# A change to a kernel

A Trainium2 kernel in Tile. Each change is traced through the code before it is run; then its result is given, and at the end why.

## The inputs

From the reference program:

~~~python
D_MODEL = 1024
BATCH = 1
SEQ = 128
DEPTH = 2
DEC_BATCH = 1
DEC_SEQ = 1024
PAST_LEN = 128
GRID_W = 64
HEAD_DIM = 64
N_ATT_HEADS = 4
ATT_WIDTH = N_ATT_HEADS * 2 * HEAD_DIM
N_FOURIER_GROUPS = 4
FOURIER_GROUP_DIM = 64
FOURIER_WIDTH = N_FOURIER_GROUPS * FOURIER_GROUP_DIM
N_GMLP_HEADS = 4
GMLP_HEAD_DIM = 64
GMLP_WIDTH = N_GMLP_HEADS * GMLP_HEAD_DIM
CHUNK = 128
MIX_WIDTH = ATT_WIDTH + FOURIER_WIDTH + GMLP_WIDTH
IN_WIDTH = 4 * ATT_WIDTH + 2 * FOURIER_WIDTH + 3 * GMLP_WIDTH
ROPE_THETA = 10000.0
DEEPNORM_ALPHA = (2.0 * DEPTH) ** 0.25
DEEPNORM_BETA = (8.0 * DEPTH) ** -0.25
LN_EPS = 1e-5
RMS_EPS = 1e-5
BLOCK_Q = 128
kernel_name = 'hybrid_diffattn_fnet_gmlp_flow_step'
_drawn_inputs = setup_inputs
def setup_inputs(seed: int = 0) -> dict:
    key = jax.random.key(seed)
    ks = jax.random.split(key, 20)
    f32 = jnp.float32
    def nrm(k, shape, s):
        return jax.random.normal(k, shape, f32) * s
    return {
        'x_prompt': nrm(ks[0], (BATCH, SEQ, D_MODEL), 1.0),
        'x_sample': nrm(ks[1], (DEC_BATCH, DEC_SEQ, D_MODEL), 1.0),
        'c': nrm(ks[2], (DEC_BATCH, D_MODEL), 1.0),
        'cache_k': nrm(ks[3], (DEC_BATCH, DEPTH, N_ATT_HEADS, PAST_LEN, 2 * HEAD_DIM), 1.0),
        'cache_v': nrm(ks[4], (DEC_BATCH, DEPTH, N_ATT_HEADS, PAST_LEN, 2 * HEAD_DIM), 1.0),
        'c_ctx': nrm(ks[5], (D_MODEL,), 1.0),
        'w_ada': nrm(ks[6], (DEPTH, D_MODEL, 3 * D_MODEL), D_MODEL ** -0.5),
        'b_ada': nrm(ks[7], (DEPTH, 3 * D_MODEL), 0.02),
        'w_in': nrm(ks[8], (DEPTH, D_MODEL, IN_WIDTH), D_MODEL ** -0.5),
        'w_out': nrm(ks[9], (DEPTH, MIX_WIDTH, D_MODEL), DEEPNORM_BETA * MIX_WIDTH ** -0.5),
        'lam_q1': nrm(ks[10], (DEPTH, HEAD_DIM), 0.1),
        'lam_k1': nrm(ks[11], (DEPTH, HEAD_DIM), 0.1),
        'lam_q2': nrm(ks[12], (DEPTH, HEAD_DIM), 0.1),
        'lam_k2': nrm(ks[13], (DEPTH, HEAD_DIM), 0.1),
        'subln_w': 1.0 + nrm(ks[14], (DEPTH, 2 * HEAD_DIM), 0.02),
        'fourier_w': nrm(ks[15], (DEPTH, N_FOURIER_GROUPS, FOURIER_GROUP_DIM, FOURIER_GROUP_DIM), FOURIER_GROUP_DIM ** -0.5),
        'gmlp_ws': nrm(ks[16], (DEPTH, N_GMLP_HEADS, CHUNK, CHUNK), CHUNK ** -0.5),
        'gmlp_bs': nrm(ks[17], (DEPTH, N_GMLP_HEADS, CHUNK), 0.02),
        'ln_g': 1.0 + nrm(ks[18], (DEPTH, D_MODEL), 0.02),
        'ln_b': nrm(ks[19], (DEPTH, D_MODEL), 0.02),
    }
def setup_inputs(seed=0):
    import zlib
    import numpy as np
    out = dict(_drawn_inputs(seed))
    spreads = {}
    factors = {'cache_k': 6.319,
     'cache_v': 5.984,
     'lam_q1': 8.0,
     'lam_k1': 8.0,
     'lam_q2': 5.034,
     'lam_k2': 4.164,
     'subln_w': 8.0,
     'gmlp_bs': 8.0}
    for name, (base, spread) in spreads.items():
        noise = np.random.default_rng([zlib.crc32(name.encode()), seed]).standard_normal(out[name].shape)
        drawn = base * np.exp(spread * noise) if base else spread * noise
        out[name] = __import__('jax').numpy.asarray(drawn.astype(out[name].dtype))
    for name, factor in factors.items():
        out[name] = (out[name] * factor).astype(out[name].dtype)
    return out
~~~

## The kernel

This version passes the check below. Parts that the changes do not touch are left out, as marked.

~~~python
import math
from contextlib import ExitStack
import numpy as np
import concourse.bass as bass
import concourse.tile as tile
from concourse import mybir
from concourse._compat import with_exitstack
F32 = mybir.dt.float32
F32R = mybir.dt.float32r
AF = mybir.ActivationFunctionType
ALU = mybir.AluOpType
AX = mybir.AxisListType
D = 1024
L = 2
H = 4
SEQ_S = 1024
SEQ_P = 128
NT = 9
TOK = 1152
CH = 384
KT = 8
ALPHA = (2.0 * L) ** 0.25
LN_EPS = 1e-5
RMS_EPS = 1e-5
LAM_INIT = [0.8 - 0.6 * math.exp(-0.3 * l) for l in range(L)]
SWAP = [k ^ 16 for k in range(32)]
PACE = 2
SHARE = [0.75, 1.25, 1, 1]
EARLY, LATE = 200, 0
MODS_POOL = (1, 4, 7)
MHEAD = 2
MFILL = 450
TAIL = 4
START_X = (1, 2, 0, 1, 1, 1, 1, 2)
START_W = (0, 0, 1, 2, 0, 0, 0, 0)
H_POOL = ()
AFF = 3
NACT = ()
NEARLY = 6
FILL = [1600, 1500, 1500, 2950]
U_Q, U_K, U_V, U_G, U_F, U_GF, U_U, U_VM, U_GM = 0, 4, 8, 12, 16, 18, 20, 22, 24
X_TAGS = {"wr": ("wraw", "woraw", "wada", "tabr", "mr", "ba"), "z": ("zz", "sh", "gt", "vT", "gmt", "gmg", "fot", "vs", "bd", "pqp", "ws", "kc", "vc", "Pp", "modacc"), "Q": ("Q", "bdr", "wsr", "h32"),
          "sq": ("sq", "wft", "dftp", "msq", "bds", "cb")}
X_BUFS = {"wr": 2, "z": 3, "Q": 2, "sq": 3, "X": 2}
X_TAGS = {n: t for t, names in X_TAGS.items() for n in names}
def f(ap):
    return ap.bitcast(F32)
@with_exitstack
def backbone_step(ctx, tc, xs, xp, cT, w_ada, b_ada, w_in, w_out, ckT, cv, lamv, wf, wsT, bsT,
                  ln_g, ln_b, cst, rope, dft, y_s, y_p, new_k, new_v):
    nc = tc.nc
    pe, dve, act, pool, sp = nc.tensor, nc.vector, nc.scalar, nc.gpsimd, nc.sync
    cp = ctx.enter_context(tc.tile_pool(name="cp", bufs=1))
    hp = ctx.enter_context(tc.tile_pool(name="hp", bufs=1))
    wp = ctx.enter_context(tc.tile_pool(name="wp", bufs=3))
    bp = ctx.enter_context(tc.tile_pool(name="bp", bufs=1))
    st = ctx.enter_context(tc.tile_pool(name="st", bufs=4))
    ps = ctx.enter_context(tc.tile_pool(name="ps", bufs=1, space=bass.MemoryType.PSUM))
    dr = ctx.enter_context(tc.tile_pool(name="dr", bufs=1, space=bass.MemoryType.DRAM))
    def psS(shape=(128, 3, 512), name="S"):
        return ps.tile(list(shape), F32, name=name, tag="S", bufs=2)
    def psM(shape=(128, 512), name="mm"):
        return ps.tile(list(shape), F32, name=name, tag="mm", bufs=2)
    def tW(shape, name="w", dt=F32R):
        return wp.tile(list(shape), dt, name=name, tag="W", bufs=3)
    def tX(shape, name="x", dt=F32):
        tag = X_TAGS.get(name, "X")
        return wp.tile(list(shape), dt, name=name, tag=tag, bufs=X_BUFS[tag])
    def tB(tag, shape, name, dt=F32R):
        return bp.tile(list(shape), dt, name=name, tag=tag, bufs=2)
    def tR(shape=(128, TOK), name="r", dt=F32):
        return bp.tile(list(shape), dt, name=name, tag="R", bufs=3)
    def tP(shape=(128, TOK), name="p", dt=F32):
        return bp.tile(list(shape), dt, name=name, tag="P", bufs=3)
    def tA(shape=(128, 2, NT, 256), name="a", dt=F32R):
        return bp.tile(list(shape), dt, name=name, tag="A", bufs=1)
    def small(shape, name, bufs=3, dt=F32):
        return st.tile(list(shape), dt, name=name, tag=name, bufs=bufs)
    cs = cp.tile([128, 256], F32, name="cs")
    sp.dma_start(cs, cst[:, 0:256])
    ident, onesm = cs[:, 0:128], cs[:, 128:256]
    rp = cp.tile([128, 2, SEQ_S], F32, name="rp")
    epsr = cp.tile([128, 1], F32, name="epsr")
    halfn = cp.tile([128, 1], F32, name="halfn")
    dve.memset(epsr, RMS_EPS)
    dve.memset(halfn, -0.5)
    sel2 = cp.tile([128, 2, 2], F32, name="sel2")
    dve.memset(sel2, 0.0)
    for c in range(2):
        dve.memset(sel2[:, c, c:c + 1], 1.0)
    csil = cp.tile([128, KT, 2], F32, name="csil")
    cb = tX([128, 34], "cb")
    modT = [cp.tile([128, 2, KT, 2], F32, name=f"modT{l}") for l in range(L)]
    gate_d = dr.tile([L, 2, D], F32, name="gate_d")
    x1_d = [dr.tile([128, D], F32, name=f"x1_{t}") for t in range(NT)]
    mix_d = [dr.tile([128, NT, 6, 128], F32, name=f"mix_{l}") for l in range(L)]
    neglam = cp.tile([128, L], F32, name="neglam")
    subs = cp.tile([128, L], F32, name="subs")
    qlo = [cp.tile([128, 2, 128], F32R, name=f"qlo{i}") for i in range(2)]
    qps = [cp.tile([128, 2, 128], F32, name=f"qp{i}") for i in range(2)]
    for t in qlo + qps:
        pool.memset(t if t.dtype == F32 else f(t), 0.0)
    def silu_c():
        sp.dma_start(cb, cT)
        c_in = cb[:, 0:16]
        e = tX([128, KT * 2], "gt")
        t = act.activation(e, c_in, AF.Tanh, scale=0.5)
        with tc.issue_after(t.ins):
            act.preload_act_table_set("natural_log_exp_and_others")
        dve.tensor_scalar(e, e, 0.5, 0.5, op0=ALU.mult, op1=ALU.add)
        c2 = csil.rearrange("p k c -> p (k c)")
        dve.tensor_tensor(c2, c_in, e, op=ALU.mult)
    def small_consts():
        lt = tB("K", [128, 512], "lamt", F32)
        sp.dma_start(lt, lamv.partition_broadcast(128))
        pr = tB("V", [128, 256], "lamp", F32)
        dve.tensor_tensor(pr, lt[:, 0:256], lt[:, 256:512], op=ALU.mult)
        s = tX([128, 4], "gt")
        dve.tensor_reduce(s, pr.rearrange("p (a d) -> p a d", a=4), axis=AX.X, op=ALU.add)
        act.activation(s, s, AF.Exp)
        for l in range(L):
            dve.scalar_tensor_tensor(neglam[:, l:l + 1], s[:, L + l:L + l + 1], -LAM_INIT[l], s[:, l:l + 1],
                                     op0=ALU.add, op1=ALU.subtract)
            dve.tensor_scalar(subs[:, l:l + 1], cb[:, 32 + l:33 + l], -0.5 * (1.0 - LAM_INIT[l]), None, op0=ALU.mult)
    def mods_bias(l, part):
        ba = tX([2, D], "ba")
        sp.dma_start(ba, b_ada[l, part * D:(part + 1) * D].partition_broadcast(2))
        return ba
    def mods_finish(l, part, acc, ba):
        for n in range(2):
            dve.tensor_tensor(ba[:, n * 512:(n + 1) * 512], acc[n], ba[:, n * 512:(n + 1) * 512], op=ALU.add)
        if part == 2:
            sp.dma_start(gate_d[l], ba)
            return
        pt = psM((128, KT, 2), "modt")
        for kt in range(KT):
            pe.transpose(pt[:, kt, :], ba[:, kt * 128:(kt + 1) * 128], ident[0:2, 0:2])
        if part == 1:
            dve.tensor_scalar(modT[l][:, 1], pt, 1.0, None, op0=ALU.add)
        else:
            dve.tensor_copy(modT[l][:, 0], pt)
    def mods(l, part):
        acc = [tX([128, D], "macc") for _ in range(2)]
        for kt in range(KT):
            w = tX([128, D], "wada")
            sp.dma_start(w, w_ada[l, kt * 128:(kt + 1) * 128, part * D:(part + 1) * D])
            for c in range(2):
                k = csil[:, kt, c:c + 1]
                if kt == 0:
                    dve.tensor_scalar(acc[c], w, k, None, op0=ALU.mult)
                elif c == 1 and kt in MODS_POOL:
                    act.activation(w, w, AF.Copy, scale=k)
                    pool.tensor_tensor(acc[c], acc[c], w, op=ALU.add)
                else:
                    dve.scalar_tensor_tensor(acc[c], w, k, acc[c], op0=ALU.mult, op1=ALU.add)
            yield 1000
        ba = mods_bias(l, part)
        mres = psS((2, 2, 512), "mres")
        for n in range(2):
            for c in range(2):
                pe.matmul(mres[:, n], lhsT=sel2[:, c], rhs=acc[c][:, n * 512:(n + 1) * 512], start=c == 0, stop=c == 1)
        mods_finish(l, part, [mres[:, n] for n in range(2)], ba)
        yield 1000
    def norm_stats(src, parts=2):
        bs = small([128, 4, 6], "bns", 2)[:, :parts]
        for i in range(parts):
            dve.bn_stats(bs[:, i], src[:, i * D // parts:(i + 1) * D // parts])
        mv = small([128, 2], "mv")
        dve.bn_aggr(mv, bs)
        rs = small([128, 2], "rs")
        dve.tensor_scalar(rs[:, 0:1], mv[:, 1:2], LN_EPS, None, op0=ALU.add)
        pool.tensor_tensor(rs[:, 1:2], rs[:, 0:1], halfn, op=ALU.pow)
        return mv[:, 0:1], rs[:, 1:2]
    def normalize(dst, src, on_act=False):
        mu, rstd = norm_stats(src)
        if on_act:
            nb = small([128, 1], "nb")
            dve.scalar_tensor_tensor(nb, mu, -1.0, rstd, op0=ALU.mult, op1=ALU.mult)
            act.activation(dst, src, AF.Identity, bias=nb, scale=rstd)
        else:
            dve.tensor_scalar(dst, src, mu, rstd, op0=ALU.subtract, op1=ALU.mult)
    x68 = []
    def load_x0(t):
        if t in (5, 6, 8):
            if t == 6:
                x68.append(tB("K", (128, 2, D), "x0", F32))
            xn = tX((128, D), "x0") if t == 5 else x68[0][:, t // 8]
        else:
            xn = (tR if t % 2 else tP)((128, D), "x0")
        sp.dma_start(xn, xp if t == 8 else xs[t * 128:(t + 1) * 128])
        return xn
    Hc = {}
    def new_h(c):
        Hc[c] = hp.tile([128, 2, KT, CH], F32R, name=f"H{c}", tag=f"H{c}", bufs=1)
    def make_h(l, t, xn):
        cnd = 1 if t == 8 else 0
        c, o = t // 3, (t % 3) * 128
        for half in range(2):
# ... lines 199 to 213 left out
            pool.tensor_tensor(lo, h32, f(hi), op=ALU.subtract)
    def make_h_pair(l, c, kp, xs3, h32):
        if c == 1 and kp % 2 == 0:
            pts = [psM((128, CH), "xt") for _ in range(2)]
# ... lines 218 to 236 left out
    def start(proj):
        raw = [hp.tile([128, 3, KT, 256], F32, name="wa", tag=f"H{c}", bufs=1) for c in (1, 2)]
# ... lines 239 to 244 left out
        def project(q):
            for kt in (2 * q, 2 * q + 1):
                for i in range(3):
                    for n, (a, b) in enumerate(((0, 0), (0, 1), (1, 0))):
                        pe.matmul(z[:, i, :CH], lhsT=proj.w[i][:, a, kt, :], rhs=Hc[0][:, b, kt, :],
                                  start=kt == 0 and n == 0, stop=kt == KT - 1 and n == 2)
# ... lines 251 to 297 left out
        for kp in range(4):
            make_h_pair(0, 2, kp, xn[6:9], h2[:, kp % 2])
    def load_unit(l, u, hi, lo, eng=pool, name="wraw"):
        raw = tX([128, KT, 128], name)
        sp.dma_start(raw, w_in[l, u].rearrange("p (k m) -> p k m", k=KT))
        act.activation(hi, raw, AF.Copy)
        eng.tensor_tensor(lo, raw, f(hi), op=ALU.subtract)
    def load_w128(l, u, name="wraw"):
        w = tW([128, 2, KT, 128], "w128")
        load_unit(l, u, w[:, 0], w[:, 1], name=name)
        return w
    def load_w256(l, u):
        whi, wlo = tW([128, KT, 256], "whi"), tW([128, KT, 256], "wlo")
        for j in range(2):
            load_unit(l, u + j, whi[:, :, j * 128:(j + 1) * 128], wlo[:, :, j * 128:(j + 1) * 128], dve if j else pool)
        return whi, wlo
    def mm_dims(w, c, late=None):
        z = psM((128, CH), "z")
        n = 0
        for kt in range(KT):
            for a, b in ((0, 0), (0, 1), (1, 0)):
                pe.matmul(z, lhsT=w[:, a, kt, :], rhs=Hc[c][:, b, kt, :], start=n == 0, stop=n == 23)
                n += 1
            if kt == 3 and late:
                late()
            yield 486
        return z
    def mm_tok(w, ts):
        z = psM((128, len(ts), 256), "zt")
        for i, t in enumerate(ts):
            c, o = t // 3, (t % 3) * 128
            n = 0
            for kt in range(KT):
                for a in range(2):
                    pe.matmul(z[:, i, :], lhsT=Hc[c][:, a, kt, o:o + 128],
                              rhs=w[0][:, kt, :], start=n == 0, stop=False)
                    n += 1
                yield 218
            for kt in range(KT):
                pe.matmul(z[:, i, :], lhsT=Hc[c][:, 0, kt, o:o + 128],
                          rhs=w[1][:, kt, :], start=False, stop=kt == KT - 1)
                if kt % 2:
                    yield 218
        return z
    def silu_to(dst, z, tmp):
        act.activation(tmp, z, AF.Exp, scale=-1.0)
        act.activation(tmp, tmp, AF.Ln, bias=1.0)
        act.activation(tmp, tmp, AF.Exp, scale=-1.0)
        dve.tensor_tensor(dst, z, tmp, op=ALU.mult)
    def rotate(z, c, scale, dst, prompt):
        n = CH if c < 2 else 256
        zz = tX([128, CH], "zz")
        sh = tX([128, CH], "sh")
        act.activation(zz, z, AF.Copy, scale=scale)
# ... lines 352 to 361 left out
    def split_k(K, sl, src):
        for m, a, b in ((0, 0, 64), (1, 64, 0)):
            act.activation(K[a:a + 64, m, sl], src[a:a + 64], AF.Copy)
            pool.tensor_tensor(K[b:b + 64, m, sl], src[a:a + 64], f(K[a:a + 64, m, sl]), op=ALU.subtract)
    res = {}
    class KUnit:
        def __init__(self, l, h):
            self.u = (l, U_K + h)
            self.l, self.h = l, h
        def begin(self):
            K = self.K = tB("K", [128, 2, TOK], "K")
            kp = self.kp = small([128, 128], "kp", 2)
            kc = tX([128, 128], "kc")
            sp.dma_start(kc, ckT[self.l, self.h])
            split_k(K, slice(SEQ_S, TOK), kc)
            res["k", self.l, self.h] = K, kp
        def chunk(self, c, z):
            r = rotate(z, c, 1.0, None, [(self.kp, slice(0, 128))])
            split_k(self.K, slice(c * CH, c * CH + r.shape[1]), r)
            if c == 2:
                sp.dma_start(new_k[self.l, self.h], self.kp)
    class QUnit:
        def __init__(self, l, h):
            self.u = (l, U_Q + h)
            self.key = ("q", l, h)
        def begin(self):
            self.r, self.p = tR(name="qr"), qps[self.key[2] % 2]
            res[self.key] = self.r, self.p
        def chunk(self, c, z):
            halves = [slice(64 * m, 64 * m + 64) for m in range(2)]
            rotate(z, c, 0.125, self.r, [(self.p[r, m], r) for m, r in enumerate(halves)])
    class VUnit:
        def __init__(self, l, h):
            self.u = (l, U_V + h)
            self.l, self.h = l, h
        def begin(self):
            V = self.V = tB("V", [128, 2, NT, 128], "V")
            self.vp = small([128, 128], "vp", 2)
            vc = tX([128, 128], "vc")
            sp.dma_start(vc, cv[self.l, self.h])
            act.activation(V[:, 0, 8], vc, AF.Copy)
            pool.tensor_tensor(V[:, 1, 8], vc, f(V[:, 0, 8]), op=ALU.subtract)
            res["v", self.l, self.h] = V, self.vp
        def chunk(self, c, z):
            vT = tX([128, CH], "vT")
            act.activation(vT, z, AF.Copy)
            return lambda: self.turn(c, vT)
        def turn(self, c, vT):
            V = self.V
            pt = psM((128, 3, 128), "vt")
            for j in range(3):
                pe.transpose(pt[:, j], vT[:, j * 128:(j + 1) * 128], ident)
            n = 3 if c < 2 else 2
            sl = slice(3 * c, 3 * c + n)
            act.activation(V[:, 0, sl], pt[:, :n], AF.Copy)
            if c == 2:
                act.activation(self.vp, pt[:, 2], AF.Copy)
                sp.dma_start(new_v[self.l, self.h], self.vp)
            dve.tensor_tensor(V[:, 1, sl], pt[:, :n], f(V[:, 0, sl]), op=ALU.subtract)
    class GUnit:
        def __init__(self, l, u, key):
            self.u = (l, u)
            self.key = key
        def begin(self):
            self.gs = res[self.key] = tR(name="gs")
        def chunk(self, c, z):
            silu_to(self.gs[:, c * CH:(c + 1) * CH], z, tX([128, CH], "gt"))
    finished = set()
    class Units:
        def __init__(self, units):
            self.units, self.w, self.loaded = units, {}, 0
        def load_to(self, i, name="wraw"):
            while self.loaded <= min(i, len(self.units) - 1):
                self.w[self.loaded] = load_w128(*self.units[self.loaded].u, name)
                self.loaded += 1
        def gen(self, which, together=False, chunks=(0, 1, 2)):
            late = None
            for g in ([which] if together else [[i] for i in which]):
                self.load_to(g[-1])
                if chunks[0] == 0:
                    for i in g:
                        self.units[i].begin()
                for c in chunks:
                    for i in g:
                        z = yield from mm_dims(self.w[i], c, late)
                        with tc.high_priority(offset=LATE):
                            late = self.units[i].chunk(c, z)
                        if c == chunks[0] and i == g[0]:
                            self.load_to(g[-1] + 1)
                        yield 0
                for i in g if chunks[-1] == 2 else ():
                    del self.w[i]
                    finished.add(self.units[i].u)
            if late:
                late()
    class Stream:
        def __init__(self, *gens):
            self.gens, self.debt = list(gens), 0.0
        def fill(self, ns):
            self.debt += ns
            while self.gens and self.debt > 0:
                try:
                    self.debt -= next(self.gens[0])
                except StopIteration:
                    self.gens.pop(0)
            if not self.gens:
                self.debt = 0.0
        def until(self, *units):
            while self.gens and not finished.issuperset(units):
                self.debt = 0.0
                self.fill(1)
        def drain(self):
            self.fill(float("inf"))
            self.debt = 0.0
    def softmax_diff(l, p1, p2, zz, name):
        rz = small([128, 2], "rz")
        dve.reciprocal(rz, zz)
        pool.tensor_scalar(p2, p2, rz[:, 1:2], neglam[:, l:l + 1], op0=ALU.mult, op1=ALU.mult)
        return dve.scalar_tensor_tensor(p1, p1, rz[:, 0:1], p2, op0=ALU.mult, op1=ALU.add)
    def square_o(o, n):
        sq = tX([128, 256], "sq")
        act.activation(sq[:, :n], o, AF.Square)
        return sq
    def finish_o(l, o, ms, sq, n, gs, sl):
        pe.matmul(ms, lhsT=onesm, rhs=sq[:, :n], start=True, stop=True)
        dve.scalar_tensor_tensor(gs[:, sl], o, subs[:, l:l + 1], gs[:, sl], op0=ALU.mult, op1=ALU.mult)
        m = tX([128, 256], "msq")[:, :n]
        act.activation(m, ms, AF.Identity, bias=epsr)
        act.activation(sq[:, :n], m, AF.Ln)
        act.activation(sq[:, :n], sq[:, :n], AF.Exp, scale=-0.5)
        pool.tensor_tensor(m, m, sq[:, :n], op=ALU.mult)
        pool.tensor_tensor(m, m, sq[:, :n], op=ALU.mult)
        pool.tensor_tensor(gs[:, sl], gs[:, sl], sq[:, :n], op=ALU.mult)
        dve.scalar_tensor_tensor(gs[:, sl], m, 3.0, gs[:, sl], op0=ALU.subtract, op1=ALU.mult)
    class Head:
        def __init__(self, l, h):
            self.l, self.h = l, h
            (self.K, self.kp), (self.qr, self.qp) = (res.pop((n, l, h)) for n in "kq")
        def begin_values(self):
            (self.V, self.vp), self.gs = (res.pop((n, self.l, self.h)) for n in "vg")
        def pack(self, p):
            qr, qs = self.qr, slice(p * 256, p * 256 + 256)
            Q = self.Q = tX([128, 2, 256], "Q", F32R)
            act.activation(Q[0:64, 0], qr[0:64, qs], AF.Copy)
            act.activation(Q[64:128, 0], qr[0:64, qs], AF.Copy)
            act.activation(Q[64:128, 1], qr[64:128, qs], AF.Copy)
            act.activation(Q[0:64, 1], qr[64:128, qs], AF.Copy)
            return Q
        def low(self, i, Q):
            ql = slice((i % 2) * 128, (i % 2) * 128 + 128)
            for m in range(2):
                r = slice(64 * m, 64 * m + 64)
                pool.tensor_tensor(qlo[i % 2][r, m], self.qr[r, i * 128:(i + 1) * 128], f(Q[r, m, ql]), op=ALU.subtract)
        def score(self, Q, i, m, zz):
            S, K = psS(), self.K
            ql = slice((i % 2) * 128, (i % 2) * 128 + 128)
            for e, q in enumerate((Q[:, m, ql], qlo[i % 2][:, m])):
                for n in range(3):
                    pe.matmul(S[:, n, :CH], lhsT=q, rhs=K[:, m, n * CH:(n + 1) * CH], start=e == 0, stop=e == 1)
            nm = small([128, 1], "nm", 4)
            dve.tensor_reduce(nm, S[:, :, :CH], axis=AX.XY, op=ALU.max, negate=True)
            P = tP(name="P")
            act.activation(P.rearrange("p (c k) -> p c k", c=3), S[:, :, :CH], AF.Exp, bias=nm,
                           accum_out=zz[:, m:m + 1])
            return P
        def transpose(self, i, a):
            if i % 2 == 0:
                self.A = tA()
            T = psS((128, 3, 4, 128), "T")
            ql = slice((i % 2) * 128, (i % 2) * 128 + 128)
            for kt in range(NT):
                pe.transpose(T[:, kt // 3, kt % 3, :], a[:, kt * 128:(kt + 1) * 128], ident)
            hi = self.A[:, 0, :, ql].rearrange("p (c k) q -> p c k q", c=3)
            lo = self.A[:, 1, :, ql].rearrange("p (c k) q -> p c k q", c=3)
            act.activation(hi, T[:, :, 0:3], AF.Copy)
            dve.tensor_tensor(lo, T[:, :, 0:3], f(hi), op=ALU.subtract)
        def values(self, p):
            pv = psS((128, 2, 256), "pv")
            for kt in range(NT):
                for e, (a, b) in enumerate(((0, 0), (0, 1), (1, 0))):
                    pe.matmul(pv[:, 0, :], lhsT=self.V[:, a, kt, :], rhs=self.A[:, b, kt, :],
                              start=kt == 0 and e == 0, stop=kt == 8 and e == 2)
            sq = square_o(pv[:, 0], 256)
            return lambda: finish_o(self.l, pv[:, 0], pv[:, 1], sq, 256, self.gs, slice(p * 256, (p + 1) * 256))
        def store(self):
            sp.dma_start(mix_d[self.l][:, :, self.h, :], self.gs.rearrange("p (t k) -> p t k", t=NT))
        def prompt(self):
            l = self.l
            nm = small([128, 2], "nmp", 2)
            zz = small([128, 2], "zzp", 2)
            P = tX([128, 2, 128], "Pp")
            for m in range(2):
                S = psM((128, 128), "sp")
                pe.matmul(S, lhsT=self.qp[:, m], rhs=self.kp, start=True, stop=True)
                dve.tensor_reduce(nm[:, m:m + 1], S, axis=AX.X, op=ALU.max, negate=True)
                act.activation(P[:, m], S, AF.Exp, bias=nm[:, m:m + 1], accum_out=zz[:, m:m + 1])
                yield 0.5 * PACE
            softmax_diff(l, P[:, 0], P[:, 1], zz, "p")
            yield 0.5 * PACE
            pt = psM((128, 128), "atp")
            pe.transpose(pt, P[:, 0], ident)
            aT = P[:, 1]
            act.activation(aT, pt, AF.Copy)
            yield 0.5 * PACE
            pv = psM((128, 2, 128), "pvp")
            pe.matmul(pv[:, 0], lhsT=self.vp, rhs=aT, start=True, stop=True)
            sq = square_o(pv[:, 0], 128)
            yield 0.5 * PACE
            finish_o(l, pv[:, 0], pv[:, 1], sq, 128, self.gs, slice(SEQ_S, TOK))
    def attention(l, fill):
        hd = Qn = None
        turn = None
        done = None
        side = Stream()
        for n in range(8 * H + 2):
            h, i = min(n // 8, H - 1), n % 8
            if n < 8 * H:
                if i == 0:
                    fill.until((l, U_K + h), (l, U_Q + h), (l, U_V + h))
                    hd = Head(l, h)
                    Qn = hd.pack(0)
                    hd.low(0, Qn)
                if i % 2 == 0:
                    Q = Qn
                zz = small([128, 2], "zz2", 4)
                with tc.high_priority(offset=EARLY):
                    p1 = hd.score(Q, i, 0, zz)
                if i < 7:
                    hd.low(i + 1, Qn)
                with tc.high_priority(offset=EARLY):
                    side.fill(1)
                yield h, 0
                with tc.high_priority(offset=EARLY):
                    p2 = hd.score(Q, i, 1, zz)
                if i % 2 == 0 and i < 6:
                    Qn = hd.pack(i // 2 + 1)
                with tc.high_priority(offset=EARLY):
                    side.fill(1)
                yield h, 1
            if done:
                if done[1] == 0:
                    fill.until((l, U_G + done[0].h))
                    done[0].begin_values()
                with tc.high_priority(offset=EARLY):
                    finish = done[0].values(done[1])
                with tc.high_priority(offset=EARLY):
                    side.fill(1)
                yield h, 2
                with tc.high_priority(offset=EARLY):
                    finish()
                if done[1] == 0:
                    side.gens.append(done[0].prompt())
                if done[1] == 3:
                    with tc.high_priority(offset=EARLY):
                        side.drain()
                    done[0].store()
                done = None
            if turn:
# ... lines 620 to 623 left out
                    done = th, ti // 2
                turn = None
                with tc.high_priority(offset=EARLY):
                    side.fill(1)
                yield h, 3
            if n < 8 * H:
                with tc.high_priority(offset=EARLY):
                    softmax_diff(l, p1, p2, zz, "s")
                turn = hd, i, p1
    TG = [[0, 1], [2, 3], [4, 5], [6, 7], [8]]
    def local_u(l):
        ug = res["u", l] = tB("V", [128, NT, 256], "ug", F32)
        w = load_w256(l, U_U)
        for ts in TG:
            z = yield from mm_tok(w, ts)
            act.activation(ug[:, ts[0]:ts[-1] + 1], z, AF.Copy)
        w = load_w256(l, U_GM)
        for ts in TG:
            z = yield from mm_tok(w, ts)
            t = tX([128, 2, 256], "gmt")[:, :len(ts)]
            g = tX([128, 2, 256], "gmg")[:, :len(ts)]
            silu_to(g, z, t)
            sl = ug[:, ts[0]:ts[-1] + 1]
            pool.tensor_tensor(sl, sl, g, op=ALU.mult)
    def local_vm(l):
        vm = res["vm", l] = tB("K", [128, NT, 256], "vm", F32)
        w = load_w256(l, U_VM)
        for ts in TG:
            z = yield from mm_tok(w, ts)
            n = len(ts) * H
            v = vm[:, ts[0]:ts[-1] + 1]
            act.activation(v, z, AF.Copy)
            mv = small([128, 2 * H, 2], "mvv", 2)
            rs = small([128, 2 * H], "rsv", 2)
            for i in range(n):
                b6 = small([128, 6], "b6", 4)
                dve.bn_stats(b6, v[:, i // H, (i % H) * 64:(i % H) * 64 + 64])
                dve.bn_aggr(mv[:, i], b6)
            dve.tensor_scalar(rs[:, :n], mv[:, :n, 1], LN_EPS, None, op0=ALU.add)
            pool.tensor_tensor(rs[:, :n], rs[:, :n], halfn.to_broadcast([128, n]), op=ALU.pow)
            yield 0
            for i in range(n):
                sl = v[:, i // H, (i % H) * 64:(i % H) * 64 + 64]
                dve.tensor_scalar(sl, sl, mv[:, i, 0:1], rs[:, i:i + 1], op0=ALU.subtract, op1=ALU.mult)
    def local_f(l):
        ff = [tX((128, 4, 256), "ff") for _ in range(2)]
        fp = [small([128, 128], n, 2) for n in ("vp", "kp")]
        res["f", l] = ff, fp
        w = load_w256(l, U_F)
        for ts in TG:
            z = yield from mm_tok(w, ts)
            t = ts[0] % 4
            if ts[0] == 8:
                for j in range(2):
                    act.activation(fp[j], z[:, 0, j * 128:(j + 1) * 128], AF.Copy)
            else:
                act.activation(ff[ts[0] // 4][:, t:t + 2], z, AF.Copy)
    def local_gmlp(l):
        ug, vm = (res.pop((n, l)) for n in ("u", "vm"))
        bs = small([128, H], "bs", 1)
        sp.dma_start(bs, bsT[l])
        vr = tA((128, 2, NT, 256), "vr")
        for j in range(2):
            cj = slice(j * 128, (j + 1) * 128)
            ws = tX([128, 2, 128], "ws")
            sp.dma_start(ws, wsT[l, :, 2 * j:2 * j + 2])
            wsr = tX([128, 2, 2, 128], "wsr", F32R)
            split(wsr[:, 0], wsr[:, 1], ws)
            split(vr[:, 0, :, cj], vr[:, 1, :, cj], vm[:, :, cj], dve if j else pool)
            mg = tP((128, NT, 128), "mg")
            for hh in range(2):
                h = 2 * j + hh
                ch = slice(h * 64, (h + 1) * 64)
                for t0, t1 in ((0, 5), (5, 9)):
                    s = psS((128, t1 - t0, 64), "sg")
                    for n, (a, b) in enumerate(((0, 0), (0, 1), (1, 0))):
                        pe.matmul(s, lhsT=wsr[:, a, hh, :], rhs=vr[:, b, t0:t1, ch], start=n == 0, stop=n == 2)
                    dve.scalar_tensor_tensor(mg[:, t0:t1, hh * 64:(hh + 1) * 64], s, bs[:, h:h + 1],
                                             ug[:, t0:t1, ch], op0=ALU.add, op1=ALU.mult)
                    yield 400
            mt = tP((128, NT, 128), "mt")
            pt = psS((128, 3, 4, 128), "mtt")
            for t in range(NT):
                pe.transpose(pt[:, t // 3, t % 3], mg[:, t], ident)
            act.activation(mt.rearrange("p (a t) k -> p a t k", a=3), pt[:, :, 0:3], AF.Copy)
            sp.dma_start(mix_d[l][:, :, 4 + j, :], mt)
            yield 1000
    def split(hi, lo, src, eng=None):
        act.activation(hi, src, AF.Copy)
        (eng or pool).tensor_tensor(lo, src, f(hi), op=ALU.subtract)
    def fourier_weights(l, j):
        wt = tX([128, 64], "wft")
        sp.dma_start(wt, wf[l, j])
        bd = tX([128, 2, 128], "bd")
        pool.memset(bd, 0.0)
        pw = psS((128, 2, 64), "pw")
        bds = tX([128, 2, 128], "bds")
        sp.dma_start(bds, cst[:, 256:512].rearrange("p (q k) -> p q k", q=2))
        for q in range(2):
            pe.matmul(pw[:, q], lhsT=bds[:, q], rhs=wt, start=True, stop=True)
        for g in range(2):
            r = slice(64 * g, 64 * g + 64)
            dve.tensor_copy(bd[r, :, 64 * g:64 * g + 64], pw[r])
        bdr = tX([128, 2, 2, 128], "bdr", F32R)
        split(bdr[:, 0], bdr[:, 1], bd)
        return bdr
    def fourier_tables(l, eo, tab):
        for hf in range(2):
            raw = tX((128, 2, 512), "tabr")
            sp.dma_start(raw, dft[eo, hf].rearrange("p (a n) -> p a n", a=2))
            sl = slice(2 * hf, 2 * hf + 2)
            split(tab[0][:, sl], tab[1][:, sl], raw, dve if hf else pool)
    PASSES = ((0, 0), (0, 1), (1, 0))
    def fourier_prepare(l):
        ff, fp = res.pop(("f", l))
        tab = {1: (tB("K", [128, 4, 512], "tabk"), tB("V", [128, 4, 512], "tabv"))}
        fourier_tables(l, 1, tab[1])
        yield 0
        fo, bdr = [], []
        for j in range(2):
            cj = slice(j * 128, (j + 1) * 128)
            w = tW((128, 4, 4, 128), "fo")
            fo.append(w)
            for eo, op in ((1, ALU.subtract), (0, ALU.add)):
                t = tX((128, 4, 128), "fot")
                dve.tensor_tensor(t, ff[0][:, :, cj], ff[1][:, :, cj], op=op)
                split(w[:, 2 * eo], w[:, 2 * eo + 1], t, pool if eo else dve)
            yield 0
        for j in range(2):
            bdr.append(fourier_weights(l, j))
            yield 0
        ta = tA((128, 2, 4, 512), "taba")
        tab[0] = ta[:, 0], ta[:, 1]
        fourier_tables(l, 0, tab[0])
        res["four", l] = fo, bdr, tab, fp
        yield 0
    def local_fourier(l):
        gsf = [res.pop(("gf", l, j)) for j in range(2)]
        fo, bdr, tab, fp = res.pop(("four", l))
        dftp = tX((128, 256), "dftp")
        sp.dma_start(dftp, cst[:, 512:768])
        for j in range(2):
            cj = slice(j * 128, (j + 1) * 128)
            w, bd = fo[j], bdr[j]
            PQ = tW((128, 2, 2, 2, 256), "PQ")
            F = res["F", l, j] = tR(name="F")
# ... lines 770 to 803 left out
            U = uv[:, 0].rearrange("p (e k) -> p e k", e=2)
# ... lines 805 to 812 left out
    def load_w_out(l):
        wo = {}
        def load(kt, hi, lo):
            raw = tX((128, D), "woraw")
            sp.dma_start(raw, w_out[l, kt * 128:(kt + 1) * 128, :])
            split(hi, lo, raw, dve if kt in (1, 2, 3) else pool)
            wo[kt] = hi, lo
# ... lines 820 to 822 left out
        h2 = hp.tile([128, 6, D], F32R, name="wo2", tag="H2", bufs=1)
# ... lines 824 to 829 left out
    MIX = (0, 1, 2, 3, 6, 7, 4, 5)
    def load_mix(l, t, first=False):
        mr = tX((128, 6, 128), "mr0" if first else "mr")
        sp.dma_start(mr, mix_d[l][:, t])
        mx = hp.tile([128, 2, KT, 128], F32R, name="mx0", tag="H1", bufs=1) if first else tW((128, 2, KT, 128), "mx")
        split(mx[:, 0, 0:6], mx[:, 1, 0:6], mr, dve if t == 8 else pool)
        return mx
    def out_proj(l, wo, mx):
        gate = tR((128, D), "gate")
        ln = tB("K", [128, 2, D], "ln", F32)
        lng, lnb = ln[:, 0], ln[:, 1]
        sp.dma_start(gate, gate_d[l, 0:1, :].partition_broadcast(128))
        sp.dma_start(lng, ln_g[l:l + 1].partition_broadcast(128))
        sp.dma_start(lnb, ln_b[l:l + 1].partition_broadcast(128))
        F = [res.pop(("F", l, j)) for j in range(2)]
        for t in (0, 1, 2, 3, 4, 5, 8, 6, 7):
# ... lines 846 to 855 left out
            for n in range(nc_):
                z = psM((128, w), "y")
                ns = slice(n * w, (n + 1) * w)
                i = 0
                for k, kt in enumerate(MIX):
                    for a, b in PASSES:
                        pe.matmul(z, lhsT=mx[:, a, k, :], rhs=wo[kt][b][:, ns], start=i == 0, stop=i == 23)
                        i += 1
                dve.tensor_tensor(r[:, ns], z, gate[:, ns], op=ALU.mult)
# ... lines 865 to 868 left out
            if last:
                mu, rstd = norm_stats(r, nc_)
                for ns in (slice(0, 512), slice(512, D)):
                    dve.scalar_tensor_tensor(r[:, ns], r[:, ns], mu, lng[:, ns], op0=ALU.subtract, op1=ALU.mult)
                for ns in (slice(0, 512), slice(512, D)):
                    dve.scalar_tensor_tensor(r[:, ns], r[:, ns], rstd, lnb[:, ns], op0=ALU.mult, op1=ALU.add)
                    sp.dma_start(y_s[t * 128:(t + 1) * 128, ns], r[:, ns])
                continue
            normalize(r, r, on_act=True)
            pool.tensor_tensor(r, r, lng, op=ALU.mult)
            dve.tensor_tensor(r, r, lnb, op=ALU.add)
            if l + 1 < L:
                sp.dma_start(x1_d[t], r)
                normalize(x, r, on_act=True)
                if t // 3 not in Hc:
                    new_h(t // 3)
                make_h(l + 1, t, x)
            else:
                sp.dma_start(y_p if t == 8 else y_s[t * 128:(t + 1) * 128], r)
    def projection(l):
        units = []
        for h in range(H):
            units += [KUnit(l, h), VUnit(l, h), QUnit(l, h), GUnit(l, U_G + h, ("g", l, h))]
        return Units(units)
    silu_c()
    proj = projection(0)
    start(proj)
    for l in range(L):
        if l:
            proj = projection(l)
        fill = Stream(proj.gen(range(0, 3), together=True, chunks=(0, 1, 2) if l else (2,)), proj.gen(range(3, 4 * H)),
                      local_vm(l), local_u(l), local_f(l))
        extra = [mods(l, 2)] + ([mods(l + 1, 0), mods(l + 1, 1)] if l + 1 < L else [])
        extra = Stream(*extra)
        with tc.manual_schedule(engines={mybir.EngineType.PE}):
            for n, (h, step) in enumerate(attention(l, fill)):
                fill.fill(FILL[h] * SHARE[step])
                if h >= MHEAD:
                    extra.fill(MFILL)
        extra.drain()
        fill.drain()
        post = Stream(local_gmlp(l), fourier_prepare(l))
        fill.gens.append(Units([GUnit(l, U_GF + j, ("gf", l, j)) for j in range(2)]).gen(range(2)))
        fill.fill(1000)
        while fill.gens:
            post.fill(700)
            fill.fill(1500)
        post.drain()
        Hc.clear()
        Stream(local_fourier(l)).drain()
        out_proj(l, load_w_out(l), load_mix(l, 0, first=True))
def _constants():
    g = np.arange
    cst = np.zeros((128, 768), np.float32)
    cst[:, 0:128] = np.eye(128)
    cst[:, 128:256] = 1.0 / 128
    a = 2 * np.pi * (np.outer(g(64), g(64)) % 64) / 64
    for i in range(2):
        s = slice(64 * i, 64 * i + 64)
        cst[s, 256 + 64 * i:320 + 64 * i] = np.cos(a)
        cst[s, 384 + 64 * i:448 + 64 * i] = -np.sin(a)
    a = 2 * np.pi * (np.outer(g(128), g(128)) % 128) / 128
    cst[:, 512:640] = np.cos(a) / math.sqrt(128 * 64)
    cst[:, 640:768] = np.sin(a) / math.sqrt(128 * 64)
    inv = (np.float32(10000.0) ** (-g(16, dtype=np.float32) / np.float32(16))).astype(np.float32)
    tok = g(SEQ_S)
    rope = np.zeros((128, 2, SEQ_S), np.float32)
    for p in range(128):
        ax, half, fr = (p % 64) // 32, (p % 32) // 16, p % 16
# ... lines 938 to 952 left out
def kernel(**inputs):
# ... lines 954 to 977 left out
    }
    outs = {"y_s": (SEQ_S, D), "y_p": (SEQ_P, D), "new_k": (L, H, 128, SEQ_P), "new_v": (L, H, SEQ_P, 128)}
    arrays = {f"in_{k}_dram": np.ascontiguousarray(v) for k, v in arrays.items()}
    nc = bacc.Bacc("TRN2", target_bir_lowering=False, num_devices=1, dynamic_dma_scratch_size=1024)
    args = [nc.dram_tensor(k, v.shape, mybir.dt.from_np(v.dtype), kind="ExternalInput").ap()
            for k, v in arrays.items()]
    args += [nc.dram_tensor(f"out_{k}_dram", s, F32, kind="ExternalOutput").ap() for k, s in outs.items()]
# ... lines 985 to 990 left out
~~~

## The check

Each version is built for the chip and then run in the instruction-level simulator with its race detector on. The run must end, and the outputs must be finite and agree with the reference within bounds. A version can fail by a data race, a semaphore race, a deadlock, NaN or inf, wrong values, a read of memory that it has not written, or a refusal by the build. The simulator fills memory that was never written with NaN and refuses most reads of bytes that still belong to an earlier tile. Tile gives a tile its slot at its first write; tiles of one tag take their slots in the order in which the code first writes them, while other ready work may be reordered; a deadlock over slots is found when the kernel is built.

## Change 1, to the kernel above

~~~diff
--- before.py
+++ after.py
@@ -28,8 +28,8 @@
 SHARE = [0.75, 1.25, 1, 1]
 EARLY, LATE = 200, 0
 MODS_POOL = (1, 4, 7)
-MHEAD = 2
-MFILL = 450
+MHEADS = (0, 1)
+MFILL = 480
 TAIL = 4
 START_X = (1, 2, 0, 1, 1, 1, 1, 2)
 START_W = (0, 0, 1, 2, 0, 0, 0, 0)
@@ -37,9 +37,9 @@
 AFF = 3
 NACT = ()
 NEARLY = 6
-FILL = [1600, 1500, 1500, 2950]
+FILL = [2450, 2450, 1600, 1700]
 U_Q, U_K, U_V, U_G, U_F, U_GF, U_U, U_VM, U_GM = 0, 4, 8, 12, 16, 18, 20, 22, 24
-X_TAGS = {"wr": ("wraw", "woraw", "wada", "tabr", "mr", "ba"), "z": ("zz", "sh", "gt", "vT", "gmt", "gmg", "fot", "vs", "bd", "pqp", "ws", "kc", "vc", "Pp", "modacc"), "Q": ("Q", "bdr", "wsr", "h32"),
+X_TAGS = {"wr": ("wraw", "woraw", "wada", "tabr", "mr", "ba"), "z": ("zz", "sh", "gt", "vT", "gmt", "gmg", "fot", "vs", "bd", "pqp", "ws", "kc", "vc", "Pp", "modacc", "vg", "fg"), "Q": ("Q", "bdr", "wsr", "h32"),
           "sq": ("sq", "wft", "dftp", "msq", "bds", "cb")}
 X_BUFS = {"wr": 2, "z": 3, "Q": 2, "sq": 3, "X": 2}
 X_TAGS = {n: t for t, names in X_TAGS.items() for n in names}
@@ -93,6 +93,8 @@
     modT = [cp.tile([128, 2, KT, 2], F32, name=f"modT{l}") for l in range(L)]
     gate_d = dr.tile([L, 2, D], F32, name="gate_d")
     x1_d = [dr.tile([128, D], F32, name=f"x1_{t}") for t in range(NT)]
+    f_d = [dr.tile([128, NT, 256], F32, name=f"f_{l}") for l in range(L)]
+    vm_d = [dr.tile([128, NT, 256], F32, name=f"vm_{l}") for l in range(L)]
     mix_d = [dr.tile([128, NT, 6, 128], F32, name=f"mix_{l}") for l in range(L)]
     neglam = cp.tile([128, L], F32, name="neglam")
     subs = cp.tile([128, L], F32, name="subs")
@@ -646,12 +648,11 @@
             sl = ug[:, ts[0]:ts[-1] + 1]
             pool.tensor_tensor(sl, sl, g, op=ALU.mult)
     def local_vm(l):
-        vm = res["vm", l] = tB("K", [128, NT, 256], "vm", F32)
         w = load_w256(l, U_VM)
         for ts in TG:
             z = yield from mm_tok(w, ts)
             n = len(ts) * H
-            v = vm[:, ts[0]:ts[-1] + 1]
+            v = tX([128, 2, 256], "vg")[:, :len(ts)]
             act.activation(v, z, AF.Copy)
             mv = small([128, 2 * H, 2], "mvv", 2)
             rs = small([128, 2 * H], "rsv", 2)
@@ -665,19 +666,26 @@
             for i in range(n):
                 sl = v[:, i // H, (i % H) * 64:(i % H) * 64 + 64]
                 dve.tensor_scalar(sl, sl, mv[:, i, 0:1], rs[:, i:i + 1], op0=ALU.subtract, op1=ALU.mult)
-    def local_f(l):
+            sp.dma_start(vm_d[l][:, ts[0]:ts[-1] + 1], v)
+    def load_vm(l):
+        vm = res["vm", l] = tB("K", [128, NT, 256], "vm", F32)
+        sp.dma_start(vm, vm_d[l])
+        yield 0
+    def load_f(l):
         ff = [tX((128, 4, 256), "ff") for _ in range(2)]
         fp = [small([128, 128], n, 2) for n in ("vp", "kp")]
+        for i in range(2):
+            sp.dma_start(ff[i], f_d[l][:, 4 * i:4 * i + 4])
+            sp.dma_start(fp[i], f_d[l][:, 8, i * 128:(i + 1) * 128])
         res["f", l] = ff, fp
+        yield 0
+    def local_f(l):
         w = load_w256(l, U_F)
         for ts in TG:
             z = yield from mm_tok(w, ts)
-            t = ts[0] % 4
-            if ts[0] == 8:
-                for j in range(2):
-                    act.activation(fp[j], z[:, 0, j * 128:(j + 1) * 128], AF.Copy)
-            else:
-                act.activation(ff[ts[0] // 4][:, t:t + 2], z, AF.Copy)
+            fg = tX([128, 2, 256], "fg")[:, :len(ts)]
+            act.activation(fg, z, AF.Copy)
+            sp.dma_start(f_d[l][:, ts[0]:ts[-1] + 1], fg)
     def local_gmlp(l):
         ug, vm = (res.pop((n, l)) for n in ("u", "vm"))
         bs = small([128, H], "bs", 1)
@@ -896,15 +904,18 @@
     for l in range(L):
         if l:
             proj = projection(l)
-        fill = Stream(proj.gen(range(0, 3), together=True, chunks=(0, 1, 2) if l else (2,)), proj.gen(range(3, 4 * H)),
-                      local_vm(l), local_u(l), local_f(l))
+        fill = Stream(proj.gen(range(0, 3), together=True, chunks=(0, 1, 2) if l else (2,)),
+                      proj.gen(range(3, 7)), local_f(l), proj.gen(range(7, 11)), local_vm(l),
+                      proj.gen(range(11, 4 * H)), load_vm(l), load_f(l), local_u(l))
         extra = [mods(l, 2)] + ([mods(l + 1, 0), mods(l + 1, 1)] if l + 1 < L else [])
         extra = Stream(*extra)
         with tc.manual_schedule(engines={mybir.EngineType.PE}):
             for n, (h, step) in enumerate(attention(l, fill)):
                 fill.fill(FILL[h] * SHARE[step])
-                if h >= MHEAD:
+                if h in MHEADS:
                     extra.fill(MFILL)
+                else:
+                    extra.drain()
         extra.drain()
         fill.drain()
         post = Stream(local_gmlp(l), fourier_prepare(l))
~~~

### Trace

1. The hunks, in order.
   - Constants: `MHEADS = (0, 1)`, `MFILL` 480, `FILL = [2450, 2450, 1600, 1700]`. These set how much filler work is traced between attention steps.
   - `X_TAGS`: `vg` and `fg` join tag `z` (3 slots).
   - New DRAM tiles `f_d` and `vm_d`, each [128, 9, 256].
   - `local_vm` stages each group in a `vg` tile and stores it. `load_vm` refills a `K` tile.
   - `load_f` fills `ff` (tag `X`) and the `vp`/`kp` smalls from `f_d`. `local_f` stages through `fg`.
   - `fill` gets a new order: units 0-2, 3-6, `local_f`, units 7-10, `local_vm`, units 11-15, loads, `local_u`.
   - `extra` runs during heads 0 and 1 and is drained afterwards.

2. Do the staged values reach their readers? `act.activation(v, z, AF.Copy)` fills [128, len, 256], DVE normalizes it in place, and the store covers `ts[0]:ts[-1] + 1`. The groups cover 0..8, so `sp.dma_start(vm, vm_d[l])` reads only written bytes. `f_d` likewise covers 0..8: `ff[0]` takes 0-3, `ff[1]` takes 4-7, and `fp[i]` takes the column halves of token tile 8, matching the former copies. These are Tile DRAM tiles, as `mix_d` is, so the store-to-load dependence is tracked. Shapes and engines are legal, since DMA touches only SBUF and DRAM.

3. Do the weight slots (tag `W`, 3) jam? Unit 6 prefetches w7 through `self.load_to(g[-1] + 1)`. Then `local_f` asks for `whi` and `wlo` while w6 and w7 hold two slots. `wlo` takes w6's slot, and w6's last matmul is earlier on PE. Unit 8's weights come after the `local_f` matmuls. Units 10 and 11 around `local_vm` repeat this pattern, so no cycle forms here.

4. Filler position must be computed, because PE is under `tc.manual_schedule` and follows the traced order. A chunk of `mm_dims` costs 8 x 486 = 3888 and a unit 11664. A `TG` pass of `mm_tok` costs 9 x 12 x 218 = 23544. Measured from the start of unit 3 in layer 0:
   - units 3-6: 0 to 46656
   - `local_f`: to 70200
   - unit 7 (G1): to 81864
   - unit 8 (K2): to 93528
   - unit 9 (V2): to 105192
   - unit 10 (Q2): from 105192

   The first `fill.until` ends with 486 consumed against 1 granted.

5. Shares per trip: step 0 gives 0.75, step 1 gives 1.25, step 3 gives 1, and step 2 gives 1 only when `done` is set, which is every second trip. The trip totals are 2, 3, 3, 4, 3, 4, 3, 4 = 26 for head 0, and 3, 4, 3, 4, 3, ... for head 1. A few lines of the `turn` block are left out; its visible `done = th, ti // 2` and the pairing in `values(p)` fix this cadence. At n=8 the grant is 1 + 26 x 2450 = 63701. The `until` for K1, V1, Q1 finds them finished (46656) and resets nothing. The same holds for G0 at n=3 and G1 at n=11 (81864 against 93101).

6. Tag `mm` has two PSUM slots. Which tiles in it wait on later PE work?
   - A `z` in progress, until its kt=7 matmul.
   - `pvp` in `prompt()`: after `sq = square_o(pv[:, 0], 128)` comes a yield, and only the next resume runs `finish_o`, whose matmul writes `pv[:, 1]` and whose readers free the tile.

   `sp`, `atp`, `modt` and `vt` are freed by ACT or DVE without further PE work.

   A third request inside the `pvp` window, with a `z` open, would therefore be fatal.

7. The window: the prompt generator is appended at n=8h+3 after `finish()`. Each `side.fill(1)` runs one yield of `0.5 * PACE` = 1. The sequence is n=8h+3 step 3: m=0; n=8h+4 step 0: m=1; step 1: softmax; step 3: `atp`; n=8h+5 step 0: `pvp`. Then step 0's fill of 0.75 x FILL runs before the next `side.fill` reaches `finish_o`.

8. Head 0, n=5: 15 shares, grant 36751 before the window and about 38588 after. V1's last `turn` sits in Q1 at kt=3, resumed at 34992 + 1458 = 36450, hence just before the window. `vt` is then copied out by ACT and DVE, `pvp` takes its slot, and the window traces kt 4 to 7 only. Two slots suffice.

9. Head 1, n=13: trips 8 to 12 give 3+4+3+4+3 = 17 shares, so the grant is 63701 + 41650 = 105351 before the window and 107188.5 after it. Q2's chunk 0 `z` starts when 105192 is consumed, below 105351, so it is traced open at n=12. At n=13 step 0 `pvp` takes the second slot. Inside the window the filler resumes at 105678, 106164, 106650 and 107136, all below 107188.5. The third of these is kt=3, where `if kt == 3 and late: late()` calls V2's `turn` for chunk 2: `late` carries from unit 9 to unit 10 within `proj.gen(range(7, 11))`. It does `pt = psM((128, 3, 128), "vt")` and three `pe.transpose` calls.

10. What frees a slot for that `vt`? `z` needs Q2's kt 4 to 7 matmuls, traced after `late()`. `pvp` needs the `pe.matmul(ms, ...)` of `finish_o`, traced after the window ends. Both are on PE behind the transposes, which wait for a slot. The `high_priority` offset reorders ready work, but PE is held by the manual schedule, so the cycle is closed.

11. Did the former pacing meet it? Head 0's window was 24001 to 25201, with V1's nearest turn at 28674. In head 1 `until` did reset; relative to unit 7 the window was 25501 to 26626, and V2's first turn at 28674. Both miss, so the count is consistent with the passing version.

12. Remaining places. `modt` of the second `mods` falls at `extra` call 36, n=10 step 3, outside a prompt window. `mres` in tag `S` is freed by DVE. `load_vm` follows unit 15 in head 3, after K2's last score, and V2's values at n=25 precede `local_u`. These close.

13. Weighing: the data path of the DRAM staging is sound. The new pacing puts `vt` between `pvp` and its `finish_o` with a `z` open, three live tiles in two PSUM slots with PE order fixed. The forecast is a slot deadlock found at build. The remaining doubt is the exact strictness of the manual PE order and the few unseen lines of `attention`.

Verdict before the run: it deadlocks (chance of passing: 10 in 100).

### Result

The version deadlocked.

~~~text
DeadlockException: Deadlock detected!
Tile bs_12471 (needed by I-12472, InstDMACopy from kernel.py::692) is waiting for a slot of tag 'bs' (without tag= or offset=, a tile's tag is its name) of pool 'st' (bufs=1); all of that tag's slots are held by bs_5774.
Tile ff_4780 (needed by I-4784, InstDMACopy from kernel.py::678) is waiting for a slot of tag 'X' of pool 'wp' (bufs=2); all of that tag's slots are held by macc_2542, macc_2543.
Tile wada_3039 (needed by I-3040, InstDMACopy from kernel.py::148) is waiting for a slot of tag 'wr' of pool 'wp' (bufs=2); all of that tag's slots are held by wraw_3028, wraw_3032.
Tile wlo_3027 (needed by I-3031, InstTensorTensor from kernel.py::306) is waiting for a slot of tag 'W' of pool 'wp' (bufs=3); all of that tag's slots are held by w128_2654, w128_2879, whi_3026.
Tile vt_2827 (needed by I-2828, InstMatmult from kernel.py::415) is waiting for a slot of tag 'mm' of pool 'ps' (bufs=2); all of that tag's slots are held by pvp_2814, z_2792.
If the tiles on a line above must be live at the same time, raise bufs= for their tag or give some of them another tag.
  line 996, in kernel: with tile.TileContext(nc, schedule_with_timeline_sim=True) as tc:
~~~

## Trying a fix

Steps 9 and 10 found it: `vt_2827` waits on `mm`, held by `pvp_2814` and `z_2792`; the other lines queue behind it. A repair must free `pvp` without later filler. Dropping the yield before `finish_o` does so for every head and pacing.

~~~diff
--- before.py
+++ after.py
@@ -569,5 +569,4 @@
             pe.matmul(pv[:, 0], lhsT=self.vp, rhs=aT, start=True, stop=True)
             sq = square_o(pv[:, 0], 128)
-            yield 0.5 * PACE
             finish_o(l, pv[:, 0], pv[:, 1], sq, 128, self.gs, slice(SEQ_S, TOK))
     def attention(l, fill):
~~~

With no filler between `pvp` and its `finish_o`, the PE work that frees `pvp` precedes any `vt` or `modt`, and the square it waits for is ScalarE work. Counts for tags `R`, `K`, `V`, `W` and `X` still close: Q2 starts after G0 is stored, and `local_u` after V2's last values. The remaining risk is a second deadlock hidden in the new pacing, in tag `z` or `S`, or in left-out lines. Values should not change. Chance of passing: 84 in 100.

The patched version passed the check.

The run confirms that one line cures the fault at this pacing; it was not run on a chip. Given up is the filler traced between the `pvp` matmul and `ms`. "for every head and pacing" is an argument from the code: one pacing was run. "A repair must free `pvp` without later filler" is false: the former pacing, with that filler, passed. `values()` has the same split in tag `S`, unmended and not at fault.

## Why change 1 failed

The rule that decides is that under a fixed PE order, two tiles that fill a two-slot PSUM tag may not both wait for PE work traced behind the PE instruction that first writes a third tile of that tag. It comes from the code, which holds PE under `tc.manual_schedule`, and from the build's message. Before the change the prompt had the same yield; the pacing and order of the filler kept the `turn` calls of V units out of its window.

On a chip. The build stops while the instructions are being ordered, so no program exists and nothing reaches a chip.

The trace in hindsight. Step 9 decides it, resting on steps 6 and 7. Its grants, 105351 and 107188.5, and its resume points recount correctly, as do steps 8 and 11. Step 5 rested partly on left-out `turn` lines, and step 13 left the strictness of the PE order open; the holders that the message names support both. Step 3's `W` check stands, and the patched version builds without touching those slots. No second fault showed.

To carry over. When filler pacing or order changes under a manually scheduled PE, recount which tiles of a two-slot PSUM tag are open at each yield, above all one whose release needs a matmul traced after that yield.
